# A change to a kernel

A Trainium2 kernel in raw Bass. Each change is traced through the code before it is run; then its result is given, and at the end why.

## The inputs

From the reference program:

~~~python
D_MODEL = 1024
BATCH = 1
SEQ = 512
DEPTH = 2
CHUNK = 64
N_MIXERS = 2
N_MLSTM = (DEPTH + 1) // 2
N_RGLRU = DEPTH // 2
ML_HEADS = 8
ML_QK_DIM = D_MODEL // 2 // ML_HEADS
ML_V_DIM = D_MODEL // ML_HEADS
ML_QK = ML_HEADS * ML_QK_DIM
ML_V = ML_HEADS * ML_V_DIM
ML_IN = 2 * ML_QK + 2 * ML_V + 2 * ML_HEADS
GATE_CAP = 15.0
ML_M_INIT = -1e30
LRU_WIDTH = D_MODEL
LRU_BLOCKS = 4
LRU_BLOCK = LRU_WIDTH // LRU_BLOCKS
CONV_WIDTH = 4
LRU_C = 8.0
_FF_RAW = -(-8 * D_MODEL // 3)
D_FF = -(-_FF_RAW // 256) * 256
EPS = 1e-6
kernel_name = "hybrid_mlstm_rglru_trunk"
~~~

The reference program's inputs, by name, type and shape:

~~~text
x: float32 [1, 512, 1024]
ml_w_in: float32 [1, 1024, 3088]
ml_b_if: float32 [1, 16]
ml_head_norm: float32 [1, 1024]
ml_w_out: float32 [1, 1024, 1024]
lru_w_in: float32 [1, 1024, 2048]
lru_conv_w: float32 [1, 4, 1024]
lru_conv_b: float32 [1, 1024]
lru_w_gate_a: float32 [1, 4, 256, 256]
lru_b_gate_a: float32 [1, 1024]
lru_w_gate_x: float32 [1, 4, 256, 256]
lru_b_gate_x: float32 [1, 1024]
lru_lambda: float32 [1, 1024]
lru_w_out: float32 [1, 1024, 1024]
norm_pre_mix: float32 [2, 1024]
norm_post_mix: float32 [2, 1024]
norm_pre_ffn: float32 [2, 1024]
norm_post_ffn: float32 [2, 1024]
ffn_w_gate: float32 [2, 1024, 2816]
ffn_w_up: float32 [2, 1024, 2816]
ffn_w_down: float32 [2, 2816, 1024]
~~~

## The kernel

This version passes the check below. Parts that the changes do not touch are left out, as marked.

~~~python
from contextlib import ExitStack
import numpy as np
import concourse.bass as bass
import concourse.mybir as mybir
F32 = mybir.dt.float32
F32R = mybir.dt.float32r
ALU = mybir.AluOpType
ACT = mybir.ActivationFunctionType
P = 128
D = 1024
S = 512
KT = D // P
TT = S // P
HALF = S // 2
HEADS = 8
DK = 64
DV = 128
# ... lines 18 to 26 left out
BC = 256
FP = FF // BC
DKT = FT // 2
N_Q, N_K, N_V, N_O = 0, 2, 4, 8
N_MLOUT = 12
# ... lines 32 to 35 left out
N_GA, N_GX = N_GB0 + 1, N_GB0 + 2
N_GB1 = N_GX + 1
N_RGOUT = N_GB1 + 3
# ... lines 39 to 41 left out
V_PREMIX, V_POSTMIX, V_PREFFN, V_POSTFFN, V_HEAD, V_CONVW, V_CONVB, V_LAM, V_BA = (
# ... lines 43 to 46 left out
RESULT_BANKS = [(0, 3), (4, 6), (1, 2), (0, 3)]
def build(nc, a, out):
    ctx = ExitStack()
    with ctx:
        free = [-(-nc.sbuf_base // 64) * 64]
        def sb(name, shape, dt=F32):
            size = int(np.prod(shape[1:])) * 4
            t = nc.alloc_sbuf_tensor_at(name, shape, dt, offset=free[0])
            free[0] += -(-size // 32) * 32
            return t
        vt = sb("vt", [P, P])
        vx = sb("vx", [P, KT])
# ... lines 59 to 65 left out
        xsh = sb("xsh", [P, KT, S], F32R)
        xsl = sb("xsl", [P, KT, S], F32R)
        y = sb("y", [P, KT, S])
        raw = [sb(f"raw{s}", [P, 2048]) for s in range(2)]
        wh = [sb(f"wh{s}", [P, 2048], F32R) for s in range(2)]
        wl = [sb(f"wl{s}", [P, 2048], F32R) for s in range(2)]
# ... lines 72 to 83 left out
        free[0] = region
# ... lines 85 to 93 left out
        early = free[0]
# ... lines 95 to 99 left out
        assert free[0] <= end, (free[0], end)
        diag_b = sil[:, 0, 0:HALF].rearrange("p (a t) -> p a t", a=2)
        free[0] = early
# ... lines 103 to 106 left out
        assert free[0] <= end
        free[0] = early
        ge, gy, gl_, gd, gi, gli, glf, gB, gm, gc, gem, gz = (
            sb(f"g{i}", [40, S]) for i in range(12))
        tg = sil[0:40, 0, :]
        assert free[0] <= end
        free[0] = region
        upad = sb("upad", [P, KT, CONV - 1 + S + 1])
        uc = sb("uc", [P, KT, S])
        at_uch = free[0]
        uch = sb("uch", [P, KT, S], F32R)
        ucl = sb("ucl", [P, KT, S], F32R)
        gel = sb("gel", [P, KT, S])
        sgi = sb("sgi", [P, 2, S])
        lamc = sb("lamc", [P, 6, KT])
        assert free[0] <= end, (free[0], end)
        free[0] = at_uch
        la = sb("la", [P, KT, S])
        lt = sb("lt", [P, KT, S])
        free[0] = xs_at
        outT = sb("outT", [P, TT, D])
        bank = [ctx.enter_context(nc.psum_tensor(f"bank{i}", [P, 512], F32))[:, :] for i in range(8)]
        M = bank[:4]
        SUM = bank[4:6]
        ROW = bank[6:8]
        def sem(name):
# ... lines 133 to 139 left out
        lo_done = sem("lo_done")
        w_used = sem("w_used")
# ... lines 142 to 149 left out
        item_done = sem("item_done")
# ... lines 151 to 200 left out
        ymh = sem("ymh")
        yml_v = sem("yml_v")
        yml_p = sem("yml_p")
# ... lines 204 to 207 left out
        gb_in = sem("gb_in")
# ... lines 209 to 211 left out
        ul = sem("ul")
        gb_done = sem("gb_done")
        gb_out = sem("gb_out")
        ga_done = sem("ga_done")
        ga_out = sem("ga_out")
        iu = sem("iu")
        ab = sem("ab")
        rsq = sem("rsq")
        one_a2 = sem("one_a2")
        roots = sem("roots")
        den_step = sem("den_step")
        ry = sem("ry")
        ryh = sem("ryh")
        ryl_v = sem("ryl_v")
        ryl_p = sem("ryl_p")
        lam_a = sem("lam_a")
        lam_v = sem("lam_v")
# ... lines 229 to 232 left out
        def kview(t, c=BC):
            n = KT if c == BC else DKT
            return t[:, 0:n * c].rearrange("p (k c) -> p k c", c=c)
# ... lines 236 to 245 left out
        first_block = [N_MLOUT, N_DOWN0, N_RGOUT, N_DOWN1]
        def item_ready(bd, i):
            n, base = first_block[bd], done_before[bd]
            if bd % 2 == 0:
                return [(item_done, base + 1), (w_used, n + 1), (item_done, base + 2), (w_used, n + 2),
                        (item_done, base + 3), (item_done, base + 4), (w_used, n + 3), (w_used, n + 4)][i]
            return (item_done, base + 1) if i == 7 else (w_used, n + 2 * i + 2) if i < 7 else (w_used, n + 16)
        def in_ready(i):
            if i < 2:
                return in_done, i + 1
            if i < 4:
                return w_used, i - 1
            b = (i - 4) // 2
            return (in_done, 3 + b) if i % 2 == 0 else (w_used, N_K + b + 1)
        def u_ready(i):
            if i < 2:
                return u_done, i + 1
            if i < 4:
                return w_used, N_U + i - 1
            b = (i - 4) // 2
# ... lines 266 to 273 stand in the diff
                return (gate_done, up_done)[b], FP * layer + 1 + j
            return w_used, nu + 2 * j + b + 1
        accs_before = [0, 13, 23, 36]
        def acc_ops(items):
            return sum(it[2] for it in items)
        @block.sync
        def _(sp):
            def load(n, src, c=BC, slot=None, wait=None, landed=None):
# ... lines 282 to 284 left out
                if wait is not None:
                    sp.wait_ge(lo_done, wait)
                sp.dma_start(kview(raw[s], c), src).then_inc(raw_in[s], 16)
# ... lines 288 to 341 left out
        def _(act):
            def hi(n, c=2048, slot=None, landed=None, used=None):
                s = n % 2 if slot is None else slot
                act.wait_ge(raw_in[s], 16 * (n // 2 + 1) if landed is None else landed)
                if used is None:
                    used = n - 1 if n >= 2 else None
                if used is not None:
                    act.wait_ge(w_used, used)
                act.activation(wh[s][:, 0:c], raw[s][:, 0:c], ACT.Copy).then_inc(hi_done, 1)
            def item(bd, i, bk, m0, nm, t0, nt, acc):
                act.wait_ge(*item_ready(bd, i))
                src = bank[bk][:, 0:nm * nt].rearrange("p (m t) -> p m t", m=nm)
# ... lines 354 to 357 left out
                act.activation(sqy[:, 0:nt] if nm == 1 else sq,
                               bank[bk][:, 0:nt] if nm == 1 else src, ACT.Square).then_inc(item_out, 1)
# ... lines 360 to 435 left out
            act.activation(gi[0:8, :], gl_[0:8, :], ACT.Exp, scale=-1.0).then_inc(g_a, 1)
            hi(4)
            act.wait_ge(g_v, 5)
            act.activation(gem[0:8, :], gm[0:8, :], ACT.Exp, scale=-2.0).then_inc(g_a, 1)
# ... lines 440 to 442 left out
            def decays(t):
# ... lines 444 to 446 left out
                for i in range(TT):
                    act.activation(dec[:, OFF[i]:OFF[i] + P], masked[t % 2][:, i, :], ACT.Exp,
                                   bias=ct[:, i, t:t + 1])
# ... lines 450 to 453 left out
            def square_nums(t):
# ... lines 455 to 457 left out
                for j in range(TT):
                    src = ROW[j // 2][:, (j % 2) * (DV + 1):(j % 2) * (DV + 1) + DV]
# ... lines 460 to 462 left out
            def out_gate(t):
                act.wait_ge(*in_ready(16 + t))
                act.activation(sigo[:, t, :], SUM[1], ACT.Sigmoid).then_inc(in_a, 1)
            def mix_hi(t):
                act.wait_ge(ym, t + 1)
                act.activation(xsh[:, t, :], y[:, t, :], ACT.Copy).then_inc(ymh, 1)
# ... lines 469 to 489 left out
            def last_tap(k0, nk, t0, nt, i):
                act.wait_ge(u_out, i + 1)
                for m in range(nk):
                    k = k0 + m
                    last = act.activation(uc[:, k, t0:t0 + nt], upad[:, k, CONV - 1 + t0:CONV - 1 + t0 + nt],
                                          ACT.Identity, scale=vt[:, CW3 + k:CW3 + k + 1],
                                          bias=vt[:, V_CONVB + k:V_CONVB + k + 1])
                last.then_inc(uc_out, 1)
            def u_hi(k):
                act.wait_ge(conv, 3 * k + 3)
                act.activation(uch[:, k, :], uc[:, k, :], ACT.Copy).then_inc(uh, 1)
            last_tap(0, 2, 0, HALF, 0)
            last_tap(2, 2, 0, HALF, 1)
            hi(N_U + 2)
            last_tap(0, 2, HALF, HALF, 2)
            last_tap(2, 2, HALF, HALF, 3)
            hi(N_U + 3)
            act.wait_ge(lam_v, 1)
            act.activation(lamc[:, 1, :], lamc[:, 0, :], ACT.Exp, scale=-1.0).then_inc(lam_a, 1)
            act.wait_ge(lam_v, 2)
            act.activation(lamc[:, 3, :], lamc[:, 2, :], ACT.Ln).then_inc(lam_a, 1)
# ... lines 511 to 514 left out
            hi(N_GB0)
            for k in (6, 7):
                last_tap(k, 1, 0, S, k)
            hi(N_GA)
            for k in range(4, 8):
                u_hi(k)
            def gelu(g):
# ... lines 522 to 559 stand in the diff
            items(2, [2, 3], ITEMS_OUT)
            hi(N_RGOUT + 3)
            boundary(2, ITEMS_OUT, N_UP1, V_PREFFN + KT)
            ffn(1, N_UP1, N_DOWN1)
            items(3, [7, 8], ITEMS_DOWN)
            for j in range(TT):
                act.wait_ge(oT, 2 * j + 2)
                act.activation(outT[:, j, 512:1024], bank[RESULT_BANKS[j][1]][:, :], ACT.Copy).then_inc(oc_a, 1)
        @block.gpsimd
        def _(pool):
            def root(dst, src, n, mean, mean_at, done):
                pool.wait_ge(mean, mean_at)
                pool.tensor_tensor(dst, src, expo[:, 0:n], ALU.pow).then_inc(done, 1)
            def ysq(bd, q):
                root(small[:, 4 + 2 * q:6 + 2 * q], small[:, 2 * q:2 * q + 2], 2, ymean, 2 * bd + q + 1, yroot)
            def hsqr(p, q):
                root(small[:, 12 + 2 * q:14 + 2 * q], small[:, 8 + 2 * q:10 + 2 * q], 2, hmean, 2 * p + q + 1, hroot)
            def residual(bd, q):
                for k in range(KT):
                    pool.wait_ge(yscaled, 16 * bd + 8 * q + k + 1)
                    t = slice(q * HALF, (q + 1) * HALF)
                    pool.tensor_tensor(h[:, k, t], h[:, k, t], y[:, k, t], ALU.add).then_inc(h_up, 1)
            def mix_lo(hi_at, src, done):
                for k in range(1, KT, 2):
                    pool.wait_ge(hi_at, k + 1)
                    pool.tensor_tensor(xsl[:, k, :], src[:, k, :], xsh[:, k, :].bitcast(F32),
                                       ALU.subtract).then_inc(done, 1)
            def xs_lo(p, q):
                for k in range(1, KT, 2):
                    pool.wait_ge(xh, 16 * p + 8 * q + k + 1)
                    t = slice(q * HALF, (q + 1) * HALF)
                    pool.tensor_tensor(xsl[:, k, t], y[:, k, t], xsh[:, k, t].bitcast(F32),
                                       ALU.subtract).then_inc(xl_p, 1)
# ... lines 593 to 622 left out
                o = DK * (1 - e)
                pool.memset(kT[o:o + DK, e:HEADS:2, :], 0.0).then_inc(kz, 1)
            pool.wait_ge(kz, 2)
            for t in range(HEADS):
                pool.wait_ge(dens, t + 1)
                pool.tensor_tensor(den[:, t % 2, 3, :], den[:, t % 2, 2, :], expo[:, 0:TT],
                                   ALU.pow).then_inc(mroot, 1)
            mix_lo(ymh, y, yml_p)
            boundary(0)
            boundary(1)
            def u_lo(k):
                pool.wait_ge(uh, k + 1)
# ... lines 635 to 640 stand in the diff
            residual(3, 0)
            ysq(3, 1)
            residual(3, 1)
        @block.vector
        def _(dve):
            def lo(n, c=2048, slot=None, count=None):
                s = n % 2 if slot is None else slot
                dve.wait_ge(hi_done, n + 1 if count is None else count)
                dve.tensor_tensor(wl[s][:, 0:c], raw[s][:, 0:c], wh[s][:, 0:c].bitcast(F32),
                                  ALU.subtract).then_inc(lo_done, 1)
            def mix_lo(k, hi_at, src, done):
                dve.wait_ge(hi_at, k + 1)
                dve.tensor_tensor(xsl[:, k, :], src[:, k, :], xsh[:, k, :].bitcast(F32),
                                  ALU.subtract).then_inc(done, 1)
            def mean(dst, src, done):
                dve.tensor_scalar(dst, src, 1.0 / D, EPS, ALU.mult, ALU.add).then_inc(done, 1)
            def to_diag(col, wait, at, done, free, free_at, diag=diag):
                dve.wait_ge(wait, at)
                if free is not None:
                    dve.wait_ge(free, free_at)
                dve.tensor_scalar(diag[:, 0, :], ident[:, :], small[:, col:col + 1], None, ALU.mult)
                dve.tensor_scalar(diag[:, 1, :], ident[:, :], small[:, col + 1:col + 2], None, ALU.mult).then_inc(done, 1)
# ... lines 663 to 670 left out
            def accumulate(bd, i, lst):
                _, m0, nm, t0, nt = lst[i]
                dve.wait_ge(item_out, items_before[bd] + i + 1)
                for m in range(nm):
                    dve.wait_ge(item_acc, accs_before[bd] + 1 + acc_ops(lst[:i]) + m)
                    dve.tensor_tensor(accy[:, t0:t0 + nt], accy[:, t0:t0 + nt], sqy[:, m * nt:(m + 1) * nt],
                                      ALU.add).then_inc(item_acc, 1)
# ... lines 678 to 680 left out
            def scale_y(bd, q, g):
                dve.wait_ge(yrow, 2 * bd + q + 1)
                t = slice(q * HALF, (q + 1) * HALF)
                for k in range(KT):
                    dve.scalar_tensor_tensor(out=y[:, k, t], in0=y[:, k, t], scalar=vt[:, g + k:g + k + 1],
                                             in1=ROW[q][:, 0:HALF], op0=ALU.mult, op1=ALU.mult).then_inc(yscaled, 1)
# ... lines 687 to 689 left out
            def xs_build(p, q, g):
# ... lines 691 to 696 left out
                for k in range(KT):
                    dve.scalar_tensor_tensor(out=y[:, k, t], in0=h[:, k, t], scalar=vt[:, g + k:g + k + 1],
                                             in1=ROW[q][:, HALF:S], op0=ALU.mult, op1=ALU.mult).then_inc(xf, 1)
# ... lines 700 to 702 left out
            def next_input(bd, q, g_post, g_pre, n=None):
                dve.wait_ge(yrow, 2 * bd + q + 1)
                t = slice(q * HALF, (q + 1) * HALF)
                for k in range(KT + 3):
                    if k < KT:
                        dve.scalar_tensor_tensor(out=y[:, k, t], in0=y[:, k, t], scalar=vt[:, g_post + k:g_post + k + 1],
                                                 in1=ROW[q][:, 0:HALF], op0=ALU.mult, op1=ALU.mult).then_inc(yscaled, 1)
# ... lines 710 to 717 left out
            def add_up(bd, q):
                at = 3 * (2 * bd + q)
                dve.wait_ge(h_sq, 16 * bd + 8 * q + 8)
                dve.tensor_tensor(hsq[:, 0:4, :], hsq[:, 0:4, :], hsq[:, 4:8, :], ALU.add).then_inc(h_acc, 1)
                dve.wait_ge(h_acc, at + 1)
                dve.tensor_tensor(hsq[:, 0:2, :], hsq[:, 0:2, :], hsq[:, 2:4, :], ALU.add).then_inc(h_acc, 1)
                dve.wait_ge(h_acc, at + 2)
                dve.tensor_tensor(accy[:, q * HALF:(q + 1) * HALF], hsq[:, 0, :], hsq[:, 1, :],
                                  ALU.add).then_inc(h_acc, 1)
# ... lines 727 to 749 left out
            def ffn(layer, nu, nd):
# ... lines 751 to 768 left out
                def half(q):
# ... lines 770 to 852 left out
            dve.tensor_tensor(gd[0:G, :], gd[0:G, :], gi[0:G, :], ALU.mult).then_inc(gT, 1)
# ... lines 854 to 856 left out
            dve.tensor_tensor_scan(out=gB[0:G, :], data0=glf[0:G, :], data1=gz[0:G, :], initial=0.0,
                                   op0=ALU.add, op1=ALU.add).then_inc(g_v, 1)
            dve.tensor_tensor_scan(out=gm[0:G, :], data0=glf[0:G, :], data1=gli[0:G, :], initial=NEG,
                                   op0=ALU.add, op1=ALU.max).then_inc(g_v, 1)
# ... lines 861 to 885 left out
            def add_mask(t):
# ... lines 887 to 889 left out
                dve.tensor_tensor(masked[t % 2][:, :, :], SUM[0][:, :].rearrange("p (j l) -> p j l", j=TT),
                                  mask[:, None, :].to_broadcast([P, TT, P]), ALU.add).then_inc(msk, 1)
            def weigh(t):
# ... lines 893 to 898 left out
                dve.tensor_tensor(pt[t % 2][:, 1024:1280], dec[:, 1024:1280], M[2][:, 0:256],
                                  ALU.mult).then_inc(ptd, 1)
            def denominators(t):
# ... lines 902 to 905 left out
                for b in range(2):
                    src = ROW[b][:, 0:2 * (DV + 1)].rearrange("p (j c) -> p j c", j=2)[:, :, DV]
# ... lines 908 to 910 left out
                dve.tensor_tensor(d[:, 1, :], d[:, 1, :], d[:, 1, :], ALU.mult).then_inc(den_step, 1)
# ... lines 912 to 914 left out
                dve.scalar_tensor_tensor(out=d[:, 2, :], in0=d[:, 1, :], scalar=EPS, in1=d[:, 0, :],
                                         op0=ALU.mult, op1=ALU.add).then_inc(dens, 1)
            def normalise(t):
# ... lines 918 to 920 left out
                for j in range(TT):
                    src = ROW[j // 2][:, (j % 2) * (DV + 1):(j % 2) * (DV + 1) + DV]
                    last = dve.tensor_scalar(nsc[t % 2][:, j, :], src, den[:, t % 2, 3, j:j + 1], None, ALU.mult)
                last.then_inc(nscd, 1)
            def gate_out(t):
                dve.wait_ge(nT, t + 1)
                dve.wait_ge(in_a, t + 1)
                dve.scalar_tensor_tensor(out=y[:, t, :], in0=M[3][:, :], scalar=vt[:, V_HEAD + t:V_HEAD + t + 1],
                                         in1=sigo[:, t, :], op0=ALU.mult, op1=ALU.mult).then_inc(ym, 1)
            for t in range(HEADS + 2):
# ... lines 931 to 934 left out
                    denominators(t - 1)
                    normalise(t - 1)
                if t in (2, 4, 6):
                    lo(9 + t // 2)
                if t >= 2:
                    gate_out(t - 2)
            for k in (0, 2, 4):
                mix_lo(k, ymh, y, yml_v)
            mix_lo(6, ymh, y, yml_v)
            lo(13)
            clear_acc(0)
            for i in range(4):
                if i % 2:
                    lo(14 + i // 2)
                accumulate(0, i, ITEMS_OUT)
            boundary(0, ITEMS_OUT, N_UP0, V_POSTMIX, V_PREFFN)
            ffn(0, N_UP0, N_DOWN0)
            boundary(1, ITEMS_DOWN, N_U, V_POSTFFN, V_PREMIX + KT)
            def u_in(k0, nk, t0, nt, bk, i):
                dve.wait_ge(*u_ready(i))
                dve.wait_ge(row_in, 3 if t0 + nt == HALF else 4)
                if nk == 1:
                    dve.tensor_tensor(upad[:, k0, CONV - 1:CONV - 1 + S], bank[bk][:, :], hrow_s[:, :],
                                      ALU.mult).then_inc(u_out, 1)
                else:
                    dve.tensor_tensor(upad[:, k0:k0 + nk, CONV - 1 + t0:CONV - 1 + t0 + nt],
                                      bank[bk][:, :].rearrange("p (m t) -> p m t", m=2),
                                      hrow_s[:, None, t0:t0 + nt].to_broadcast([P, nk, nt]), ALU.mult).then_inc(u_out, 1)
            def gb_row(g, b0):
                for m in range(2):
                    dve.wait_ge(*gb_ready(g, m))
                    dve.tensor_tensor(gel[:, 2 * g + m, :], bank[b0 + m][:, :], hrow_s[:, :],
                                      ALU.mult).then_inc(gb_in, 1)
            def convolve(k, ready):
                dve.wait_ge(uc_out, ready)
                for j in range(CONV - 1):
# ... lines 971 to 973 left out
                    dve.scalar_tensor_tensor(out=uc[:, k, :], in0=upad[:, k, j:j + S], scalar=vt[:, w:w + 1],
                                             in1=uc[:, k, :], op0=ALU.mult, op1=ALU.add).then_inc(conv, 1)
# ... lines 976 to 981 left out
            dve.scalar_tensor_tensor(out=lamc[:, 0, :], in0=vt[:, V_LAM:V_LAM + KT], scalar=-1.0,
                                     in1=vt[:, V_LAM:V_LAM + KT], op0=ALU.mult, op1=ALU.max).then_inc(lam_v, 1)
            dve.wait_ge(lam_a, 1)
            dve.tensor_scalar(lamc[:, 2, :], lamc[:, 1, :], 1.0, None, ALU.add).then_inc(lam_v, 1)
            dve.memset(upad[:, :, 0:CONV - 1], 0.0).then_inc(upz, 1)
            dve.wait_ge(upz, 1)
            for k in range(KT):
                if k == 2:
                    lo(N_U + 3)
# ... lines 991 to 993 left out
                if k == 6:
                    lo(N_GB0)
# ... lines 996 to 998 left out
            lo(N_GA)
            gb_row(0, 0)
            dve.wait_ge(lam_a, 2)
            dve.reciprocal(lamc[:, 4, :], lamc[:, 2, :])
            dve.scalar_tensor_tensor(out=lamc[:, 5, :], in0=lamc[:, 2, :], scalar=-1.0, in1=lamc[:, 1, :],
                                     op0=ALU.add, op1=ALU.subtract).then_inc(upz, 1)
            dve.wait_ge(upz, 2)
            dve.tensor_tensor(lamc[:, 4, :], lamc[:, 4, :], lamc[:, 5, :], ALU.mult).then_inc(upz, 1)
            dve.wait_ge(upz, 3)
            dve.tensor_tensor(lamc[:, 3, :], lamc[:, 4, :], lamc[:, 3, :], ALU.subtract).then_inc(upz, 1)
            dve.wait_ge(upz, 4)
            dve.scalar_tensor_tensor(out=lamc[:, 2, :], in0=vt[:, V_LAM:V_LAM + KT], scalar=0.0, in1=lamc[:, 3, :],
                                     op0=ALU.min, op1=ALU.add).then_inc(upz, 1)
# ... lines 1012 to 1050 stand in the diff
                if i % 2:
                    lo(N_RGOUT + 2 + i // 2)
                accumulate(2, i, ITEMS_OUT)
            boundary(2, ITEMS_OUT, N_UP1, V_POSTMIX + KT, V_PREFFN + KT)
# ... lines 1055 to 1062 left out
            def result(j):
                dve.wait_ge(oT, 2 * j + 1)
                dve.tensor_copy(outT[:, j, 0:512], bank[RESULT_BANKS[j][0]][:, :]).then_inc(oc_v, 1)
            scale_y(3, 1, V_POSTFFN + KT)
            for j in range(TT):
                result(j)
        @block.tensor
        def _(pe):
            def products(dst, sh, sl, mh, ml, first, last):
                pe.matmul(dst, sh, mh, start=first, stop=False)
                pe.matmul(dst, sh, ml, start=False, stop=False)
                return pe.matmul(dst, sl, mh, start=False, stop=last)
            def split_block(n, mm, dst, t0, nt, ready=None, between={}):
                s = n % 2
                for k in range(KT):
                    if k in between:
                        between[k]()
                    if ready is not None:
                        ready(k)
                    c = slice(mm * P, (mm + 1) * P)
                    last = products(dst, kview(wh[s])[:, k, c], kview(wl[s])[:, k, c],
                                    xsh[:, k, t0:t0 + nt], xsl[:, k, t0:t0 + nt], k == 0, k == KT - 1)
                return last
            def full_block(n, banks, done, waits=None, ready=None):
                pe.wait_ge(lo_done, n + 1)
                for mm in range(2):
                    if waits is not None:
                        waits(mm)
                    last = split_block(n, mm, banks[mm], 0, S, ready if mm == 0 else None)
                    last.then_inc(w_used if mm else done, 1)
            def sum_y(bd, q, accs):
                pe.wait_ge(item_acc, accs)
                for j in range(2):
                    t = q * HALF + j * P
                    last = pe.matmul(SUM[q][:, j:j + 1], accy[:, t:t + P], ones[:, 0:1], start=(j == 0),
                                     stop=(j == 1), skip_group_check=True)
# ... lines 1099 to 1114 left out
            def mix_ready(even, odd):
                return lambda k: pe.wait_ge(odd if k % 2 else even, k // 2 + 1)
            def xs_ready(p, q):
                def ready(k):
# ... lines 1119 to 1125 left out
            def first_two(n, p, done, bd=None):
                dn = done if isinstance(done, tuple) else (done, done)
                for b in range(2):
                    pe.wait_ge(lo_done, n + b + 1)
                    for mm in range(2):
                        between = {}
                        if bd is not None and b == 0 and mm == 1:
                            between = {0: lambda: sum_y_b(bd)}
                        if bd is not None and b == 1 and mm == 0:
                            between = {3: lambda: row_y(bd, 1)}
                        if bd is not None and b == 1 and mm == 1:
                            between = {4: lambda: sum_h(bd, 0)}
                        last = split_block(n + b, mm, M[b][:, mm * HALF:(mm + 1) * HALF], 0, HALF,
                                           xs_ready(p, 0) if b == 0 and mm == 0 else None, between)
                    last.then_inc(dn[b], 1)
                for b in range(2):
                    for mm in range(2):
                        between = {}
                        if bd is not None:
                            between = [[{}, {4: lambda: row_h(p, 0)}],
                                       [{4: lambda: sum_h(bd, 1)}, {6: lambda: row_h(p, 1)}]][b][mm]
                        last = split_block(n + b, mm, M[2 + b][:, mm * HALF:(mm + 1) * HALF], HALF, HALF,
                                           xs_ready(p, 1) if b == 0 and mm == 0 else None, between)
                    last.then_inc(w_used, 1)
            accs_after = {0: (ITEMS_OUT, 6, 8), 1: (ITEMS_DOWN, 8, 9), 2: (ITEMS_OUT, 6, 8), 3: (ITEMS_DOWN, 8, 9)}
            def sum_y_b(bd):
                lst, _, nb = accs_after[bd]
                sum_y(bd, 1, accs_before[bd] + 1 + acc_ops(lst[:nb]))
            def sum_y_a(bd):
                lst, na, _ = accs_after[bd]
                sum_y(bd, 0, accs_before[bd] + 1 + acc_ops(lst[:na]))
            def out_proj(bd, n, ready):
                base = items_before[bd]
                full_block(n, [M[0], M[1]], item_done, ready=ready)
                full_block(n + 1, [M[2], M[3]], item_done)
                for b in range(2):
                    pe.wait_ge(lo_done, n + 3 + b)
                    pe.wait_ge(item_out, base + b + 1)
                    for mm in range(2):
                        last = split_block(n + 2 + b, mm, M[b][:, mm * HALF:(mm + 1) * HALF], 0, HALF)
                    last.then_inc(item_done, 1)
                for b in range(2):
                    pe.wait_ge(item_out, base + b + 3)
                    for mm in range(2):
                        between = {}
                        if b == 0 and mm == 1:
                            between = {0: lambda: sum_y_a(bd), 5: lambda: row_y(bd, 0)}
                        last = split_block(n + 2 + b, mm, M[2 + b][:, mm * HALF:(mm + 1) * HALF], HALF, HALF,
                                           between=between)
                    last.then_inc(w_used, 1)
            def down_part(s, part, dst, t0, nt, between={}):
                for k in range(DKT):
                    if k in between:
                        between[k]()
                    kk = part * DKT + k
                    last = products(dst, kview(wh[s], P)[:, k, :], kview(wl[s], P)[:, k, :],
                                    acth[:, kk, t0:t0 + nt], actl[:, kk, t0:t0 + nt],
                                    kk == 0, kk == FT - 1)
                return last
            def ffn(layer, nu, nd):
# ... lines 1186 to 1188 left out
                with pe.Fori(1, FP) as j:
                    for b, done in ((0, gate_done), (1, up_done)):
                        pe.wait_ge(lo_done, nu + 1 + b + 2 * j)
                        for mm in range(2):
                            if b == 0:
                                pe.wait_ge(gate_in, base + 2 * j - 1 + mm)
                                if mm:
                                    pe.wait_ge(up_in, base + 2 * j - 1)
                            else:
                                pe.wait_ge(up_in, base + 2 * j - 1 + mm)
                            for k in range(KT):
                                c = slice(mm * P, (mm + 1) * P)
                                last = products(M[2 * b + mm][:, :], kview(wh[b])[:, k, c], kview(wl[b])[:, k, c],
                                                xsh[:, k, :], xsl[:, k, :], k == 0, k == KT - 1)
                            last.then_inc(w_used if mm else done, 1)
# ... lines 1204 to 1206 left out
                with pe.Fori(0, 3) as i:
                    for t in range(2):
                        pe.wait_ge(item_out, it - 1 + t + 2 * i)
                        for part in range(2):
                            pe.wait_ge(lo_done, nd + 1 + part + 2 * t + 4 * i)
                            if part:
                                pe.wait_ge(act_l, base + 22)
                            down_part(part, part, M[t][:, :], 0, S).then_inc(w_used, 1)
                pe.wait_ge(item_out, it + 5)
                for part in range(2):
                    pe.wait_ge(lo_done, nd + 13 + part)
                    down_part(part, part, M[0][:, :], 0, S).then_inc(w_used, 1)
                pe.wait_ge(item_out, it + 6)
                for part in range(2):
                    pe.wait_ge(lo_done, nd + 15 + part)
                    last = down_part(part, part, M[1][:, 0:HALF], 0, HALF)
                last.then_inc(item_done, 1)
                pe.wait_ge(up_in, base + 22)
                down_part(0, 0, M[2][:, 0:HALF], HALF, HALF,
                          {5: lambda: sum_y_a(bd), 9: lambda: row_y(bd, 0)}).then_inc(w_used, 1)
                down_part(1, 1, M[2][:, 0:HALF], HALF, HALF).then_inc(w_used, 1)
# ... lines 1228 to 1237 left out
            pe.transpose(bank[0][:, P:P + KT], vrow2[:, :], ident[0:KT, 0:KT]).then_inc(vT_done, 1)
# ... lines 1239 to 1248 left out
            for b in range(2):
                full_block(N_K + b, [M[2 * b], M[2 * b + 1]], in_done,
                           waits=lambda mm, b=b: pe.wait_ge(in_v, 2 * b + mm + 1))
# ... lines 1252 to 1258 left out
            for b in range(4):
                n = N_V + b
                pe.wait_ge(lo_done, n + 1)
                for bb in range(2):
# ... lines 1263 to 1270 left out
                    last.then_inc(w_used if bb else in_done, 1)
            OFF = [0, 512, 1024, 896]
            def scores(t):
# ... lines 1274 to 1278 left out
                for i in (0, 1, 2, 3):
                    dst = [M[0][:, :], M[1][:, 0:384], M[2][:, 0:256], M[1][:, 384:512]][i]
# ... lines 1281 to 1293 left out
            def turn(t):
# ... lines 1295 to 1297 left out
                for j in range(TT):
                    last = pe.transpose(M[3][:, j * P:(j + 1) * P], nsc[t % 2][:, j, :], ident[:, :])
                last.then_inc(nT, 1)
            def out_gate(t):
                if t % 2 == 0:
                    pe.wait_ge(lo_done, N_O + t // 2 + 1)
                if t:
                    pe.wait_ge(in_a, t)
                split_block(N_O + t // 2, t % 2, SUM[1], 0, S).then_inc(w_used if t % 2 else in_done, 1)
            pe.wait_ge(gT_out, 1)
            pe.wait_ge(in_v, 16)
            for t in range(HEADS + 2):
                if t < HEADS:
                    scores(t)
                if 1 <= t <= HEADS:
                    outputs(t - 1)
                if t < HEADS:
                    out_gate(t)
                if t >= 2:
                    turn(t - 2)
            out_proj(0, N_MLOUT, mix_ready(yml_v, yml_p))
            ffn(0, N_UP0, N_DOWN0)
            first_two(N_U, 2, u_done, 1)
            for b in range(2):
                full_block(N_U + 2 + b, [M[2 * b], M[2 * b + 1]], u_done,
# ... lines 1323 to 1348 stand in the diff
            for q in range(2):
                if q == 1:
                    row_y(3, 1)
                pe.wait_ge(h_up, 48 + 8 * q + 8)
                for jj in range(2):
                    j = 2 * q + jj
                    for b in range(2):
                        dst = RESULT_BANKS[j][b]
# ... lines 1357 to 1360 left out
                        for k in range(4):
                            last = pe.transpose(bank[dst][:, k * P:(k + 1) * P],
# ... lines 1363 to 1382 left out
~~~

## The check

Each version is built for the chip and then run in the instruction-level simulator with its race detector on. The run must end, and the outputs must be finite and agree with the reference within bounds. A version can fail by a data race, a semaphore race, a deadlock, NaN or inf, wrong values, a read of memory that it has not written, or a refusal by the build. The simulator fills memory that was never written with NaN and refuses most reads of bytes that still belong to an earlier tile.

## Change 1, to the kernel above

~~~diff
--- before.py
+++ after.py
@@ -266,8 +266,13 @@
             return (u_done, 3 + b) if i % 2 == 0 else (w_used, N_U + 3 + b)
         def gb_ready(g, m):
             return (gb_done, g + 1) if m == 0 else (w_used, N_GB0 + 1 if g == 0 else N_GB1 + g)
+        def gate_index(m, g):
+            return KT * (m // 4) + 4 * g + m % 4
         def ga_ready(m, g):
-            return (ga_done, (KT - 1) * g + m + 1) if m < KT - 1 else (w_used, N_GA + g + 1)
+            i = gate_index(m, g)
+            return (ga_done, i + (i < 12)) if m < KT - 1 else (w_used, N_GA + g + 1)
+        def gate_bank(m, g):
+            return bank[(2 + gate_index(m, g)) % 8]
         def gate_ready(layer, b, j, m):
             nu = (N_UP0, N_UP1)[layer]
             if m == 0:
@@ -522,38 +527,48 @@
                 for m in range(2):
                     act.wait_ge(gb_in, 2 * g + m + 1)
                     act.activation(gel[:, 2 * g + m, :], gel[:, 2 * g + m, :], ACT.Gelu_apprx_tanh).then_inc(gb_out, 1)
+            def gates(b):
+                for m in range(4 * b, 4 * b + 4):
+                    act.wait_ge(*ga_ready(m, 0))
+                    act.activation(y[:, m, :], gate_bank(m, 0)[:, :], ACT.Sigmoid,
+                                   bias=vt[:, V_BA + m:V_BA + m + 1]).then_inc(ga_out, 1)
+                for m in range(4 * b, 4 * b + 4):
+                    act.wait_ge(*ga_ready(m, 1))
+                    if m >= 2:
+                        act.wait_ge(iu, m - 1)
+                    act.activation(sgi[:, m % 2, :], gate_bank(m, 1)[:, :], ACT.Sigmoid,
+                                   bias=vx[:, m:m + 1]).then_inc(ga_out, 1)
+            def decay(b):
+                act.wait_ge(ga_out, KT * b + 4)
+                for m in range(4 * b, 4 * b + 4):
+                    act.activation(la[:, m, :], y[:, m, :], ACT.Exp, scale=lamc[:, 4, m:m + 1])
+                    act.activation(lt[:, m, :], y[:, m, :], ACT.Tanh, scale=lamc[:, 5, m:m + 1]).then_inc(ab, 1)
+            def sqrts(b):
+                act.wait_ge(one_a2, 4 * b + 4)
+                act.activation(lt[:, 4 * b:4 * b + 4, :], lt[:, 4 * b:4 * b + 4, :], ACT.Sqrt).then_inc(roots, 1)
+            def out_hi(lo_tile, hi_tile):
+                for m in range(lo_tile, hi_tile):
+                    act.wait_ge(ry, m + 1)
+                    act.activation(xsh[:, m, :], lt[:, m, :], ACT.Copy).then_inc(ryh, 1)
             gelu(0)
             hi(N_GX)
-            for m in range(KT):
-                act.wait_ge(*ga_ready(m, 0))
-                act.activation(y[:, m, :], bank[2 + m % 2][:, :], ACT.Sigmoid,
-                               bias=vt[:, V_BA + m:V_BA + m + 1]).then_inc(ga_out, 1)
+            gates(0)
+            act.wait_ge(lam_v, 3)
+            decay(0)
             hi(N_GB1)
-            for m in range(KT):
-                act.wait_ge(*ga_ready(m, 1))
-                if m >= 2:
-                    act.wait_ge(iu, m - 1)
-                act.activation(sgi[:, m % 2, :], bank[2 + m % 2][:, :], ACT.Sigmoid,
-                               bias=vx[:, m:m + 1]).then_inc(ga_out, 1)
+            sqrts(0)
+            gates(1)
             hi(N_GB1 + 1)
-            act.wait_ge(lam_v, 3)
-            act.wait_ge(w_used, N_GX + 1)
-            act.wait_ge(ga_out, 2 * KT)
-            for m in range(KT):
-                act.activation(la[:, m, :], y[:, m, :], ACT.Exp, scale=lamc[:, 4, m:m + 1])
-                act.activation(lt[:, m, :], y[:, m, :], ACT.Tanh, scale=lamc[:, 5, m:m + 1]).then_inc(ab, 1)
-            for m in range(0, KT, 4):
-                act.wait_ge(one_a2, m + 4)
-                act.activation(lt[:, m:m + 4, :], lt[:, m:m + 4, :], ACT.Sqrt).then_inc(roots, 1)
-            for g in range(1, 4):
-                gelu(g)
-                if g == 1:
-                    hi(N_GB1 + 2)
-                if g == 2:
-                    hi(N_RGOUT)
-            for m in range(KT):
-                act.wait_ge(ry, m + 1)
-                act.activation(xsh[:, m, :], lt[:, m, :], ACT.Copy).then_inc(ryh, 1)
+            decay(1)
+            hi(N_GB1 + 2)
+            sqrts(1)
+            gelu(1)
+            out_hi(0, 4)
+            gelu(2)
+            hi(N_RGOUT)
+            out_hi(4, 6)
+            gelu(3)
+            out_hi(6, 8)
             hi(N_RGOUT + 1)
             items(2, [0, 1], ITEMS_OUT)
             hi(N_RGOUT + 2)
@@ -635,6 +650,10 @@
                 pool.tensor_tensor(ucl[:, k, :], uc[:, k, :], uch[:, k, :].bitcast(F32), ALU.subtract).then_inc(ul, 1)
             for k in range(KT):
                 u_lo(k)
+            for m in range(KT):
+                pool.wait_ge(ga_out, gate_index(m, 1) + 1)
+                pool.wait_ge(ul, m + 1)
+                pool.tensor_tensor(uc[:, m, :], uc[:, m, :], sgi[:, m % 2, :], ALU.mult).then_inc(iu, 1)
             mix_lo(ryh, lt, ryl_p)
             boundary(2)
             ysq(3, 0)
@@ -1012,39 +1031,50 @@
             dve.wait_ge(upz, 5)
             dve.tensor_scalar(lamc[:, 4, :], lamc[:, 2, :], LRU_C, None, ALU.mult)
             dve.tensor_scalar(lamc[:, 5, :], lamc[:, 2, :], -LRU_C, None, ALU.mult).then_inc(lam_v, 1)
-            lo(N_GX)
-            for m in range(KT):
-                if m == 2:
-                    lo(N_GB1)
-                dve.wait_ge(ga_out, KT + m + 1)
-                dve.wait_ge(ul, m + 1)
-                dve.tensor_tensor(uc[:, m, :], uc[:, m, :], sgi[:, m % 2, :], ALU.mult).then_inc(iu, 1)
-            lo(N_GB1 + 1)
-            gb_row(1, 0)
-            for m in range(KT):
-                dve.wait_ge(ab, m + 1)
-                dve.tensor_tensor(y[:, m, :], la[:, m, :], la[:, m, :], ALU.mult).then_inc(rsq, 1)
-                dve.wait_ge(rsq, m + 1)
-                dve.scalar_tensor_tensor(out=lt[:, m, :], in0=y[:, m, :], scalar=1.0, in1=lt[:, m, :],
-                                         op0=ALU.add, op1=ALU.mult).then_inc(one_a2, 1)
-            for m in range(KT):
-                dve.wait_ge(roots, m // 4 + 1)
-                dve.wait_ge(iu, m + 1)
-                dve.tensor_tensor(uc[:, m, :], lt[:, m, :], uc[:, m, :], ALU.mult).then_inc(rsq, 1)
-                dve.wait_ge(rsq, KT + 2 * m + 1)
-                dve.tensor_tensor_scan(out=y[:, m, :], data0=la[:, m, :], data1=uc[:, m, :], initial=0.0,
-                                       op0=ALU.mult, op1=ALU.add).then_inc(rsq, 1)
-                dve.wait_ge(rsq, KT + 2 * m + 2)
+            def one_minus_a2(b):
+                for m in range(4 * b, 4 * b + 4):
+                    dve.wait_ge(ab, m + 1)
+                    dve.tensor_tensor(y[:, m, :], la[:, m, :], la[:, m, :], ALU.mult).then_inc(rsq, 1)
+                    dve.wait_ge(rsq, 8 * b + m + 1)
+                    dve.scalar_tensor_tensor(out=lt[:, m, :], in0=y[:, m, :], scalar=1.0, in1=lt[:, m, :],
+                                             op0=ALU.add, op1=ALU.mult).then_inc(one_a2, 1)
+            def recurrence(b):
+                for m in range(4 * b, 4 * b + 4):
+                    n = 4 * b + 4 + 2 * m
+                    dve.wait_ge(roots, b + 1)
+                    dve.wait_ge(iu, m + 1)
+                    dve.tensor_tensor(uc[:, m, :], lt[:, m, :], uc[:, m, :], ALU.mult).then_inc(rsq, 1)
+                    dve.wait_ge(rsq, n + 1)
+                    dve.tensor_tensor_scan(out=y[:, m, :], data0=la[:, m, :], data1=uc[:, m, :], initial=0.0,
+                                           op0=ALU.mult, op1=ALU.add).then_inc(rsq, 1)
+            def gated(m):
+                dve.wait_ge(rsq, 4 * (m // 4) + 4 + 2 * m + 2)
                 dve.wait_ge(gb_out, m + 1)
                 dve.tensor_tensor(lt[:, m, :], y[:, m, :], gel[:, m, :], ALU.mult).then_inc(ry, 1)
-                if m == 1:
-                    lo(N_GB1 + 2)
-                    gb_row(2, 2)
-                if m == 3:
-                    lo(N_RGOUT)
-                    gb_row(3, 0)
-            for k in range(0, KT, 2):
-                mix_lo(k, ryh, lt, ryl_v)
+            lo(N_GX)
+            one_minus_a2(0)
+            lo(N_GB1)
+            recurrence(0)
+            gated(0)
+            gated(1)
+            lo(N_GB1 + 1)
+            one_minus_a2(1)
+            gb_row(1, 2)
+            lo(N_GB1 + 2)
+            gated(2)
+            gated(3)
+            recurrence(1)
+            mix_lo(0, ryh, lt, ryl_v)
+            mix_lo(2, ryh, lt, ryl_v)
+            gb_row(2, 0)
+            gated(4)
+            gated(5)
+            lo(N_RGOUT)
+            mix_lo(4, ryh, lt, ryl_v)
+            gb_row(3, 4)
+            gated(6)
+            gated(7)
+            mix_lo(6, ryh, lt, ryl_v)
             lo(N_RGOUT + 1)
             clear_acc(2)
             for i in range(4):
@@ -1323,26 +1353,28 @@
                            waits=lambda mm, b=b: pe.wait_ge(u_out, 2 * b + mm + 1))
             full_block(N_GB0, [M[0], M[1]], gb_done, waits=lambda mm: pe.wait_ge(u_out, 5 + mm))
             pe.wait_ge(u_out, 8)
-            for g, n in ((0, N_GA), (1, N_GX)):
-                pe.wait_ge(lo_done, n + 1)
-                for m in range(KT):
-                    if g == 0:
-                        pe.wait_ge(ul, 2 * (m // 2) + 2)
-                    if g or m >= 2:
-                        pe.wait_ge(ga_out, KT * g + m - 1)
-                    for k in range(2):
-                        kk, c = 2 * (m // 2) + k, slice((m % 2) * P, (m % 2 + 1) * P)
-                        last = products(bank[2 + m % 2], kview(wh[n % 2])[:, kk, c],
-                                        kview(wl[n % 2])[:, kk, c], uch[:, kk, :], ucl[:, kk, :], k == 0, k == 1)
-                    last.then_inc(w_used if m == KT - 1 else ga_done, 1)
+            for half in range(2):
+                for g, n in ((0, N_GA), (1, N_GX)):
+                    pe.wait_ge(lo_done, n + 1)
+                    for m in range(4 * half, 4 * half + 4):
+                        i = gate_index(m, g)
+                        if g == 0:
+                            pe.wait_ge(ul, 2 * (m // 2) + 2)
+                        if i >= KT:
+                            pe.wait_ge(ga_out, i - KT + 1)
+                        elif i >= 6:
+                            pe.wait_ge(gb_in, i - 5)
+                        for k in range(2):
+                            kk, c = 2 * (m // 2) + k, slice((m % 2) * P, (m % 2 + 1) * P)
+                            last = products(gate_bank(m, g), kview(wh[n % 2])[:, kk, c],
+                                            kview(wl[n % 2])[:, kk, c], uch[:, kk, :], ucl[:, kk, :], k == 0, k == 1)
+                        last.then_inc(w_used if m == KT - 1 else ga_done, 1)
             for b in range(3):
-                def bank_read(mm, b=b):
-                    if b == 1:
-                        pe.wait_ge(ga_out, 16)
-                    else:
-                        pe.wait_ge(gb_out, (1 if b == 0 else 3) + mm)
-                full_block(N_GB1 + b, [M[0], M[1]] if b != 1 else [M[2], M[3]], gb_done, waits=bank_read)
-            pe.wait_ge(gb_out, 8)
+                b0 = (2, 0, 4)[b]
+                def bank_read(mm, b0=b0):
+                    pe.wait_ge(ga_out, KT + (b0 - 2) % 8 + mm + 1)
+                full_block(N_GB1 + b, [bank[b0], bank[b0 + 1]], gb_done, waits=bank_read)
+            pe.wait_ge(gb_in, 6)
             out_proj(2, N_RGOUT, mix_ready(ryl_v, ryl_p))
             ffn(1, N_UP1, N_DOWN1)
             sum_y_b(3)
~~~

### Trace

1. Hunks in order.
- Helpers: `gate_index`, `gate_bank` and a new `ga_ready`. Gates now rotate over all eight banks.
- ScalarE: `gates`, `decay` and `sqrts` in two halves, `out_hi` in three parts. Touched are `y`, `sgi`, `la`, `lt`, `xsh` and `ga_out`, `ab`, `roots`, `ryh`. The waits on `w_used, N_GX + 1` and `ga_out, 2 * KT` go, and `out_hi` moves ahead of `gelu(2)` and `gelu(3)`.
- GpSimd: the `uc * sgi` product, incrementing `iu`, moves here.
- VectorE: `one_minus_a2`, `recurrence`, `gated`, with `gb_row` and `mix_lo` interleaved. Among those touched are `rsq`, `one_a2`, `ry` and `xsl`.
- TensorE: half/gate loop, new banks for the `N_GB1` blocks, and a final `gb_in, 6` wait.

2. Gate counting. PE order gives i = 0..3 (g 0, m 0..3), 4..7 (g 1), 8..11, 12..15. Index 11 (m = 7, g = 0) increments `w_used`, so `ga_done` reaches 11 after i = 10 and 12 after i = 12. The formula `i + (i < 12)` gives 1 for i = 0, 11 for i = 10, 12 for i = 12 and 14 for i = 14. Index 11 waits for `w_used` N_GA + 1 and index 15 for N_GX + 1. All agree.

3. Are the banks free? Banks are 2..7, 0, 1, then again. i = 6 and 7 wait `gb_in` 1 and 2, the reads by `gb_row(0, 0)` of banks 0 and 1. i = 8..15 wait `ga_out` 1..8, the read of gate i − 8 in the same bank. For i = 0 and 1, `u_out, 8` covers banks 2 and 3. Banks 4..7 carried the sums and rows of boundary 1; VectorE's printed row reads there precede its `u_in`, which also waits `row_in` 3 or 4 before `u_out`. Some readers of these banks are in left-out lines, so nothing further is claimed on them.

4. The `N_GB1` blocks. b = 0 uses banks 2, 3 with waits `ga_out` 9, 10 (i = 8, 9). b = 1 uses banks 0, 1 with waits 15, 16 (i = 14, 15). b = 2 uses banks 4, 5 with waits 11, 12 (i = 10, 11). The reads `gb_row(1, 2)`, `gb_row(2, 0)` and `gb_row(3, 4)` name the same banks. `out_proj` needs banks 0..3, and `gb_in` 6 covers g = 0..2. Bank 4 is next written by `sum_y_a(2)`, behind `item_acc`, which VectorE raises only after `gb_row(3, 4)`.

5. Does `decay(0)` overwrite `uch`/`ucl` too early, since `la` and `lt` start at `at_uch`? Half 0 reads kk 0..3 only; ScalarE has passed `ga_done` 8 (i = 7), and the Trainium skill's tensor engine page says matmuls complete in program order. Tiles 0..3 are dead by then. Tiles 4..7 are written after `w_used` N_GX + 1. That suspicion is answered by `ga_ready(3, 1)` and `ga_ready(7, 1)`.

6. `sgi` and `uc`. Gate m = 2 waits `iu` 1 and m = 4 waits `iu` 3, so a slot is reused only after the product m − 2. GpSimd waits `ga_out` 5 for m = 0, 8 for m = 3, 13 for m = 4. `ul, m + 1` orders it after its own `u_lo`. All operands are SBUF, which GpSimd may access.

7. `rsq`: `one_minus_a2(0)` makes 1..4; `recurrence(0)` waits 5 at m = 0 and ends at 12; `one_minus_a2(1)` waits 13..16; `recurrence(1)` runs 17..24. `gated` waits 6, 8, 10, 12, 18, 20, 22, 24, each the matching scan. `sqrts(0)` needs `one_a2` 4 and `sqrts(1)` 8. These fit.

8. Can the queues block? ScalarE's `hi(N_GB1)` needs PE to finish i = 11, which needs `ga_out` 4 at most, given in `gates(0)`. `hi(N_GB1 + 2)` needs the first GB1 block, fed by `lo(N_GB1)` and `ga_out` 10. VectorE's `gated(2)` needs `gelu(1)`, behind `sqrts(1)`, behind `one_a2` 8, already raised. `mix_lo(0)` needs `out_hi(0, 4)`, which needs `ry` 1..4. `gb_row(2, 0)` precedes `gated(4)`, which needs `gelu(2)`. No cycle appears.

9. Is `xsh` free when `out_hi(0, 4)` writes it? `out_hi` does `act.activation(xsh[:, m, :], lt[:, m, :], ACT.Copy)`. The GB1 blocks run through `full_block`, and `split_block` reads `xsh[:, k, t0:t0 + nt], xsl[:, k, t0:t0 + nt]` for all k, for both mm. So blocks N_GB1 + 1 and N_GB1 + 2 still need the old `xsh` tiles 0..3 as mixer input.
The removed order ran `gelu(g)` for g = 1..3 first; `gelu(3)` waits `gb_in` 8, which follows the last GB1 matmul. Now only `gelu(1)` stands ahead of `out_hi(0, 4)`, waiting `gb_in` 3 and 4.

10. Does another wait supply that order? ScalarE's strongest `w_used` wait before the write is `hi(N_GB1 + 2)`, with used N_GB1 + 1: block N_GB1 only. `ry` 1..4 come from `gated(0)`..`gated(3)`, whose VectorE predecessors include `gb_row(1, 2)` and `lo(N_GB1 + 2)`; these show block N_GB1 read out and the weights for N_GB1 + 2 ready, not the matmuls done. The `gb_row(2, 0)` call, which would show block N_GB1 + 1 complete, comes after. On the PE side block N_GB1 + 1 waits `lo_done` and `ga_out` 15, 16, and block N_GB1 + 2 waits `lo_done` and `ga_out` 11, 12; neither involves `ryh`. The write and the reads are unordered in both directions.

11. The same for `xsl`: `mix_lo(0, ryh, lt, ryl_v)` and `mix_lo(2, ...)` on VectorE come before `gb_row(2, 0)`, and GpSimd's `mix_lo(ryh, lt, ryl_p)` writes tile 1 as soon as `ryh` is 2. PE may still be streaming `xsl` for those blocks. `out_hi(4, 6)` follows `gelu(2)` with `gb_in` 6, so it too is unordered with block N_GB1 + 2. Only `out_hi(6, 8)`, behind `gelu(3)`, is safe.

12. Weighing: counters, banks and the `la`/`lt` alias hold on printed lines, and no deadlock was found. The missing order on `xsh` and `xsl` between the early output copies and the two last GB1 blocks exists on every schedule, whether or not the timing actually corrupts values. Wrong values would be its consequence; the race detector should meet it first. The forecast is a data race.

Verdict before the run: it fails with a data race (chance of passing: 4 in 100).

### Result

The version failed with a data race.

~~~text
RaceCondition: Single-core race (core 0)
WRITE(xsh_57) without proper synchronization with prior op READ(xsh_57) which is PE instruction #3633, but this WRITE is only synchronized with PE instructions through #3606.
Prior Instruction I-5548 :  PE Matmult out=[dt.float32@bank1_set:[[512, 128], [1, 512]]] in=[dt.float32r@xsh_57_set:[[4096, 128], [1, 512]], dt.float32r@wl0_64_set+128:[[2048, 128], [1, 128]]] start_tensor_calc=False stop_tensor_calc=False tile_size=(128, 128) tile_position=(0, 0) 
Current Instruction I-962 : ACT Activation wait:S[ry]>=1 out=[dt.float32r@xsh_57_set:[[4096, 128], [1, 512]]] in=[dt.float32@lt_115_set:[[4096, 128], [1, 512]], 0, 1, 0] func=ActivationFunctionType.Copy  update:S[ryh]++1
~~~

## Trying a fix

Steps 9 to 11 found it: the `ry` 1 write of `xsh` by ScalarE is ordered only through PE #3606, while #3633, into `bank1`, is block `N_GB1 + 1`. A repair that keeps the copies in `xsh` and `xsl` must order the first copy after block `N_GB1 + 2`, here by `w_used` `N_GB1 + 3`. Through `ryh` that covers `xsl`.

~~~diff
--- before.py
+++ after.py
@@ -564,4 +564,5 @@
             sqrts(1)
             gelu(1)
+            act.wait_ge(w_used, N_GB1 + 3)
             out_hi(0, 4)
             gelu(2)
~~~

`gb_ready(3, 1)` names the same count, raised by the last matmul that reads the old `xsh` and `xsl`. No deadlock should follow: the last two blocks need `lo(N_GB1 + 2)` and `ga_out` up to 16, all ahead of `mix_lo(0)`, and not `gb_row(2, 0)`. All `out_hi` and `mix_lo` calls then follow the reads. The remaining risk is a later fault in left-out lines that the early stop hid; a pass is likely. Chance of passing: 88 in 100.

The patched version passed the check.

The pass confirms that the `w_used` wait removes the reported race; the patched version was not run on a chip. The patch cures the fault, and through `ryh` the same wait orders the `xsl` writes. It gives up the overlap of the early copies with blocks N_GB1 + 1 and N_GB1 + 2. Moving all `out_hi` calls behind `gelu(3)`, with VectorE's `mix_lo` calls behind `gb_row(3, 4)`, would also give the order; that version was not run.

## Why change 1 failed

The rule comes from the code and the message: with no barrier between, a write needs a path of semaphore waits from every earlier read of the same bytes by another engine. Before the change `gelu(3)` supplied it, since its last `gb_in` wait follows the last read of the old mixer input. A chip is exposed too: the Trainium skill's architecture page calls unsynced concurrent access a real hazard. Whether values are corrupted there was not tested.

The trace in hindsight. Steps 9 and 10 decided it, and step 11 rightly carried the missing order over to `xsl`.

Step 10 is false in one clause: it says `ry` 1..4 have "VectorE predecessors" that "include `gb_row(1, 2)` and `lo(N_GB1 + 2)`". `gated(0)` and `gated(1)` run before both, so this holds for `ry` 3 and 4 only. ScalarE's own `gelu(1)` still waits `gb_in` 4, so the conclusion stands.

Step 1 is too broad where it says that `out_hi` "moves ahead of `gelu(2)` and `gelu(3)`". Only `out_hi(0, 4)` stands ahead of both; `out_hi(4, 6)` stands between them and `out_hi(6, 8)` behind both, as step 11 has it.

The patched version leaves the counts, banks and queue order of steps 2 to 8 as they were, and its pass shows no failure in them. In step 3 the earlier readers of banks 4 to 7 rest partly on left-out lines.

To carry over. When a write moves ahead of waits in a reordered schedule, list the last reader of the overwritten buffer on each engine and check that a remaining wait reaches that reader, not merely the block before it.
